# A change to a kernel

A Trainium2 kernel in Tile. Each change is traced through the code before it is run; then its result is given, and at the end why.

## The reference

~~~python
import numpy as np
def setup_inputs():
    batch, heads, seq, dim = (8, 12, 1024, 64)
    return {'Q': np.random.randn(batch, heads, seq, dim).astype(np.float32), 'K': np.random.randn(batch, heads, seq, dim).astype(np.float32), 'V': np.random.randn(batch, heads, seq, dim).astype(np.float32), 'stride': 64}
def reference(Q: np.ndarray, K: np.ndarray, V: np.ndarray, stride: int) -> np.ndarray:
    batch, heads, seq, dim = Q.shape
    scale = 1.0 / np.sqrt(dim)
    result = np.zeros_like(V)
    for i in range(seq):
        attend_positions = np.arange(0, seq, stride)
        q = Q[:, :, i:i + 1, :].copy()
        k = K[:, :, attend_positions, :].copy()
        v = V[:, :, attend_positions, :].copy()
        scores = np.einsum('bhqd,bhkd->bhqk', q, k) * scale
        weights = np.exp(scores - np.max(scores, axis=-1, keepdims=True))
        weights = weights / (np.sum(weights, axis=-1, keepdims=True) + 1e-10)
        result[:, :, i, :] = np.einsum('bhqk,bhkd->bhqd', weights, v)[:, :, 0, :]
    return result.astype(np.float32)
import numpy as _np_drawn
_drawn = setup_inputs
def setup_inputs():
    _np_drawn.random.seed(228257001)
    return _drawn()
~~~

## The kernel

This version passes the check below.

~~~python
import dataclasses
import math
from contextlib import ExitStack
import concourse.bass as bass
import concourse.tile as tile
from concourse import bass_utils, mybir
from concourse._compat import with_exitstack
FP32 = mybir.dt.float32
BF16 = mybir.dt.bfloat16
I16 = mybir.dt.int16
I32 = mybir.dt.int32
AF = mybir.ActivationFunctionType
ALU = mybir.AluOpType
def _ap_with(ap: bass.AP, new_ap, extra_offset: int = 0) -> bass.AP:
    return dataclasses.replace(
        ap, ap=[list(p) for p in new_ap], offset=ap.offset + extra_offset
    )
def _copy(nc, out: bass.AP, in_: bass.AP):
    sides = [
        mybir.BassSymbolicTensorAccessPattern(
            ap=side.ap, dtype=side.dtype, bass_ap=side,
            is_dma=True, for_custom_bir_dma=True,
        )
        for side in (in_, out)
    ]
    return nc.sync.add_instruction(
        mybir.InstDMACopy(
            name=nc.get_next_instruction_name(), engine=mybir.EngineType.SP,
            ins=sides[:1], outs=sides[1:], queue="qSPDynamicHW",
            mode="Copy",
        )
    )
class Program:
    ENGINES = ("PE", "DVE", "ACT", "POOL", "SP")
    def __init__(self, nc, tc):
        self.nc, self.tc, self.ops = nc, tc, []
        self.writer, self.readers = {}, {}
    def op(self, engine, fn, reads=(), writes=(), after=(), lane=None, gate=None, gates=(), looped=False, last=False):
        i = len(self.ops)
        deps, own = set(after), set()
        for k in reads:
            deps.add(self.writer.get(k))
            own.add(self.writer.get(k))
        for k in writes:
            deps.update(self.readers.get(k, ()))
            deps.add(self.writer.get(k))
            own.add(self.writer.get(k))
        deps.discard(None)
        for k in reads:
            self.readers.setdefault(k, []).append(i)
        for k in writes:
            self.writer[k], self.readers[k] = i, []
        self.ops.append(dict(
            engine=engine, fn=fn, lane=lane or engine, deps=deps, own=own,
            gate=gate, gates=gates, last=last, looped=looped,
        ))
        return i
    def plan(self):
        known = {e: {} for e in self.ENGINES}
        before = {e: {} for e in self.ENGINES}
        signals = set()
        carriers = {}
        for i, o in enumerate(self.ops):
            if o["gate"]:
                carriers.setdefault(o["gate"], []).append(i)
        def learn(e, d):
            for k, v in self.ops[d]["done"].items():
                known[e][k] = max(known[e].get(k, -1), v)
        for i, o in enumerate(self.ops):
            e, waits, gate_waits = o["engine"], [], list(o["gates"])
            for gate, n in o["gates"]:
                assert carriers[gate][n - 1] < i, (i, gate, n)
                learn(e, carriers[gate][n - 1])
            for d in sorted(o["deps"], reverse=True):
                p = self.ops[d]
                if p["lane"] == e and (e == "PE" or d not in o["own"]):
                    continue
                if known[e].get(p["lane"], -1) >= d:
                    continue
                assert not o["looped"], ("needs more gates", i, e, d, p["lane"])
                while d is not None and self.ops[d]["gate"]:
                    later = (j for j in range(d + 1, i) if self.ops[j]["lane"] == p["lane"])
                    d = next(later, None)
                if d is None:
                    raise AssertionError(("nothing behind the gate", i, e, p["gate"]))
                else:
                    waits.append(d)
                learn(e, d)
            o["waits"], o["gates"] = waits, gate_waits
            signals.update(waits)
            done = dict(known[e])
            if o["lane"] == e:
                for k, v in before[e].items():
                    done[k] = max(done.get(k, -1), v)
                before[e] = done
            done[o["lane"]] = i
            o["done"] = done
        counts = {}
        for i, o in enumerate(self.ops):
            transfer = o["lane"] != o["engine"]
            o["step"] = 16 if transfer else int(i in signals or o["engine"] == "PE" or o["last"])
            if o["gate"]:
                assert not transfer and i not in signals, (i, o)
                o["step"] = 0
            assert o["step"] or o["gate"] or not o["looped"], (i, o)
            if o["step"]:
                counts[o["lane"]] = counts.get(o["lane"], 0) + o["step"]
            o["count"] = counts.get(o["lane"], 0)
        return counts, list(carriers)
    def emit(self, loop, taken):
        nc = self.nc
        engines = {
            "PE": nc.tensor, "DVE": nc.vector, "ACT": nc.scalar,
            "POOL": nc.gpsimd, "SP": nc.sync,
        }
        counts, names = self.plan()
        sems = {lane: nc.alloc_semaphore(f"at_{lane}") for lane in counts}
        gates = {name: nc.alloc_semaphore(f"gate_{name}") for name in names}
        with self.tc.tile_critical(no_gpsimd_drain=True):
            for e in ("ACT", "DVE", "POOL"):
                engines[e].addr_align(128, max_nops=0)
            begun = False
            for o in self.ops:
                if o["looped"]:
                    if not begun:
                        loop(sems, gates)
                        begun = True
                    continue
                for gate, n in o["gates"]:
                    assert o["engine"] == "PE"
                    engines[o["engine"]].wait_ge(gates[gate], n - begun * taken.get(gate, 0))
                for d in o["waits"]:
                    p = self.ops[d]
                    engines[o["engine"]].wait_ge(sems[p["lane"]], p["count"])
                r = o["fn"]()
                if o["gate"]:
                    r.then_inc(gates[o["gate"]], 1)
                elif o["step"]:
                    r.then_inc(sems[o["lane"]], o["step"])
            nc.sync.wait_ge(sems["ACT"], counts["ACT"])
        stores = [(sems[lane], n) for lane, n in counts.items() if lane.startswith("out")]
        return stores, [*sems.values(), *gates.values()]
@with_exitstack
def kernel_body(
    ctx: ExitStack,
    tc: tile.TileContext,
    Q: bass.AP,
    K: bass.AP,
    V: bass.AP,
    stride: int,
    out: bass.AP,
):
    nc = tc.nc
    B, H, S, D = Q.shape
    NK = S // stride
    scale = 1.0 / math.sqrt(D)
    P = 128
    HG = 4
    NG = B * H // HG
    NC = NG // 2
    SD = S * D
    TURN = 2
    assert B * H == NG * HG and S == 1024 and D == 64 and NK == 16 and NG % TURN == 0
    QBUFS = 11
    OBUFS = 8
    RUN = 2
    sb = ctx.enter_context(tc.tile_pool(name="sb", bufs=1))
    ps = ctx.enter_context(tc.tile_pool(name="ps", bufs=1, space=bass.MemoryType.PSUM))
    edge = sb.tile([P, 32], FP32, name="edge")
    qn = [sb.tile([P, 32 * D], FP32, name=f"qn{i}") for i in range(QBUFS)]
    out_all = [sb.tile([P, RUN, 2, 16, D], FP32, name=f"out_sb{i}") for i in range(OBUFS // RUN)]
    out_sb = [out_all[i // RUN][:, i % RUN] for i in range(OBUFS)]
    k_raw = sb.tile([P, NC, D], FP32, name="k_raw")
    v_raw = sb.tile([P, NC, D], FP32, name="v_raw")
    qb = [sb.tile([P, 32 * D], BF16, name=f"qb{i}") for i in range(2)]
    qt = [sb.tile([P, 32 * D], BF16, name=f"qt{i}") for i in range(2)]
    k_bf = sb.tile([P, NC, D], BF16, name="k_bf")
    k_r = sb.tile([P, NC, D], BF16, name="k_r")
    v_bf = sb.tile([P, NC, D], BF16, name="v_bf")
    v_rep = sb.tile([P, NC, 2, D], BF16, name="v_rep")
    identity = sb.tile([P, P], BF16, name="identity")
    perm_v = sb.tile([P, 2, 2, 2, 2, NK], BF16, name="perm_v")
    s_sel = sb.tile([P, 4], BF16, name="s_sel")
    mask = sb.tile([P, 4, D], BF16, name="mask")
    k_t = sb.tile([P, NG, 2, 4 * NK], BF16, name="k_t")
    v_all = [sb.tile([P, 4, D], BF16, name=f"v_all{i}") for i in range(2)]
    top = [sb.tile([P, 32], FP32, name=f"top{i}") for i in range(2)]
    low = sb.tile([P, 32, NK], FP32, name="low")
    ex = [sb.tile([P, 32, NK], FP32, name=f"ex{i}") for i in range(2)]
    total = [sb.tile([P, 32], FP32, name=f"total{i}") for i in range(2)]
    rec = [sb.tile([P, 32], FP32, name=f"rec{i}") for i in range(2)]
    wt = [sb.tile([P, 32, NK], BF16, name=f"wt{i}") for i in range(2)]
    wb = [sb.tile([P, 8, D], BF16, name=f"wb{i}") for i in range(2)]
    sc_ps = [ps.tile([P, 512], FP32, name=f"sc{i}") for i in range(2)]
    tp_ps = [ps.tile([P, 8, D], BF16, name=f"tp{i}") for i in range(2)]
    o_ps = ps.tile([P, 4, 512], FP32, name="o")
    prog = Program(nc, tc)
    op = prog.op
    stored = {}
    def load(g):
        n = 32
        op("SP", lambda: _copy(
            nc, qn[g % QBUFS],
            _ap_with(Q, [[HG * SD // n, n], [1, HG * SD // n]], g * HG * SD),
        ), writes=[f"qn{g % QBUFS}{h}" for h in range(2)], lane=f"q{g % QBUFS}")
    kv_src = [[stride * D, P], [2 * HG * SD, NC], [1, D]]
    def load_rows(name, tile_, src, lane):
        op("SP", lambda: nc.sync.dma_start(tile_, _ap_with(src, kv_src)),
           writes=[name], lane=lane)
    load_rows("k_raw", k_raw, K, f"out{OBUFS - 2}")
    load(0)
    load_rows("v_raw", v_raw, V, f"out{OBUFS - 1}")
    for g in range(1, QBUFS):
        load(g)
    op("POOL", lambda: nc.gpsimd.memset(identity, 0.0), writes=["identity"])
    op("POOL", lambda: nc.gpsimd.affine_select(
        out=identity, in_=identity, compare_op=ALU.not_equal, fill=1.0, base=0,
        pattern=[[-1, P]], channel_multiplier=1,
    ), reads=["identity"], writes=["identity"])
    id_v = identity.rearrange("p (c b a k) -> p c b a k", c=2, b=2, a=2)
    for c in range(2):
        for a in range(2):
            op("POOL", lambda c=c, a=a: nc.gpsimd.tensor_copy(
                out=perm_v[:, c, a],
                in_=id_v[:, c, :, a].unsqueeze(1).to_broadcast([P, 2, 2, NK]),
            ), reads=["identity"], writes=[f"perm{c}{a}"])
    op("DVE", lambda: nc.vector.memset(k_t, 0.0),
       writes=[f"k_t{m}{c}{s}" for m in range(2) for c in range(2) for s in range(4)])
    op("DVE", lambda: nc.vector.tensor_reduce(
        out=s_sel, in_=identity.rearrange("p (h s k) -> p s h k", h=2, s=4),
        op=ALU.max, axis=mybir.AxisListType.XY,
    ), reads=["identity"], writes=["s_sel"])
    op("POOL", lambda: nc.gpsimd.tensor_copy(
        out=mask, in_=s_sel.unsqueeze(2).to_broadcast([P, 4, D])
    ), reads=["s_sel"], writes=["mask"])
    halves = (slice(0, 4), slice(4, NC))
    def key_rows(m):
        part = halves[m]
        op("ACT", lambda: nc.scalar.copy(k_bf[:, part], k_raw[:, part]),
           reads=["k_raw"], writes=[f"k_bf{m}"])
        op("DVE", lambda: nc.vector.transpose(
            k_r[:, part].rearrange("p n d -> p (n d)").bitcast(I32),
            k_bf[:, part].rearrange("p n d -> p (n d)").bitcast(I32),
        ), reads=[f"k_bf{m}"], writes=[f"k_r{m}"])
    def keys(m, c, h, engine):
        part = halves[m]
        src, dst = 32 * (2 * c + h // 2), 32 * h
        col = 32 * (h % 2) + NK * (h // 2)
        fn = {
            "DVE": nc.vector.tensor_copy, "POOL": nc.gpsimd.tensor_copy, "ACT": nc.scalar.copy,
        }[engine]
        op(engine, lambda: fn(
            k_t[dst : dst + 32, 2 * part.start + c : 2 * part.stop : 2, :, col : col + NK],
            k_r[src : src + 32, part].rearrange(
                "p n (a k f) -> p a n f k", a=2, f=2
            )[:, h % 2],
        ), reads=[f"k_r{m}"], writes=[f"k_t{m}{c}{h}"])
    def value_rows(n):
        rows = o_ps[:, 2 * n : 2 * n + 2, 0 : NC // 2 * D].rearrange("p c (n d) -> p c n d", d=D)
        def products():
            for c in range(2):
                r = nc.tensor.matmul(
                    rows[:, c], lhsT=perm_v[:, c].rearrange("p a i b k -> p (a i b k)"),
                    rhs=v_bf[:, 6 * n : 6 * n + 6], start=True, stop=True,
                )
            return r
        op("PE", products, reads=["v_bf"] + [f"perm{c}{a}" for c in range(2) for a in range(2)],
           writes=[f"o{n}"])
        op("ACT", lambda: nc.scalar.copy(
            v_rep[:, 6 * n : 6 * n + 6].rearrange("p n c d -> p c n d"), rows
        ), reads=[f"o{n}"], writes=[f"v_rep{n}"])
    def values(g):
        op("POOL", lambda: nc.gpsimd.tensor_tensor(
            out=v_all[g % 2], in0=mask,
            in1=v_rep[:, g // 2, g % 2].unsqueeze(1).to_broadcast([P, 4, D]), op=ALU.mult,
        ), reads=["mask", f"v_rep{g // 12}"], writes=[f"v{g % 2}"])
    half = 16 * D
    def cast(g, shared):
        q, b = qn[g % QBUFS], qb[g % 2]
        if shared:
            op("ACT", lambda: nc.scalar.copy(b[:, half:], q[:, half:]),
               reads=[f"qn{g % QBUFS}1"], writes=[f"qb{g % 2}1"])
            op("POOL", lambda: nc.gpsimd.tensor_copy(out=b[:, 0:half], in_=q[:, 0:half]),
               reads=[f"qn{g % QBUFS}0"], writes=[f"qb{g % 2}0"])
        else:
            op("POOL", lambda: nc.gpsimd.tensor_copy(out=b, in_=q),
               reads=[f"qn{g % QBUFS}{h}" for h in range(2)],
               writes=[f"qb{g % 2}{h}" for h in range(2)])
    def transpose(g):
        k_in = {0: "00", 1: "01", 8: "10", 9: "11"}.get(g)
        words = qt[g % 2].bitcast(I32)
        op("DVE", lambda: nc.vector.transpose(
            _ap_with(words, [words.ap[0], [1, 2], [D, 16], [2, 32]]), qb[g % 2].bitcast(I32),
        ), reads=[f"qb{g % 2}0", f"qb{g % 2}1"] + [f"k_t{k_in}{h}" for h in range(4) if k_in],
           writes=[f"qt{g % 2}"], gate="turned")
    def score_products(g, k):
        for i in range(8):
            for f in range(2):
                r = nc.tensor.matmul(
                    _ap_with(
                        sc_ps[g % 2], [sc_ps[g % 2].ap[0], [64, 2], [1, 32]],
                        extra_offset=128 * (i // 2) + 32 * (i % 2),
                    ),
                    lhsT=_ap_with(qt[g % 2], [qt[g % 2].ap[0], [2, P]], extra_offset=2 * P * i + f),
                    rhs=k_t[:, k, f], start=f == 0, stop=f == 1,
                )
        return r
    def scores(g, looped):
        op("PE", None if looped else lambda: score_products(g, g),
           reads=[f"qt{g % 2}"] + [f"k_t{int(g >= 8)}{g % 2}{h}" for h in range(4)],
           writes=[f"sc{g % 2}"], gates=[("turned", g + 1)], looped=looped)
    def largest(g):
        s = sc_ps[g % 2].rearrange("p (t k) -> p t k", k=NK)
        m = top[g % 2]
        op("DVE", lambda: nc.vector.tensor_reduce(
            out=m, in_=s, op=ALU.max, axis=mybir.AxisListType.X,
        ), reads=[f"sc{g % 2}"], writes=[f"top{g % 2}"])
        op("DVE", lambda: nc.vector.tensor_tensor(
            out=low, in0=s, in1=m.unsqueeze(2).to_broadcast([P, 32, NK]), op=ALU.subtract,
        ), reads=[f"sc{g % 2}", f"top{g % 2}"], writes=["low"])
    def raise_(g):
        op("ACT", lambda: nc.scalar.activation(
            out=ex[g % 2], in_=low, func=AF.Exp, bias=0.0, scale=scale,
        ), reads=["low"], writes=[f"ex{g % 2}"])
    def sums(g):
        op("DVE", lambda: nc.vector.tensor_reduce(
            out=total[g % 2], in_=ex[g % 2], op=ALU.add, axis=mybir.AxisListType.X,
        ), reads=[f"ex{g % 2}"], writes=[f"total{g % 2}"])
        op("DVE", lambda: nc.vector.reciprocal(rec[g % 2], total[g % 2]),
           reads=[f"total{g % 2}"], writes=[f"rec{g % 2}"])
    def weights(g):
        op("POOL", lambda: nc.gpsimd.tensor_tensor(
            out=wt[g % 2], in0=ex[g % 2],
            in1=rec[g % 2].unsqueeze(2).to_broadcast([P, 32, NK]), op=ALU.mult,
        ), reads=[f"ex{g % 2}", f"rec{g % 2}"], writes=[f"wt{g % 2}"], gate="weighted")
    def turn_products(g):
        for c in range(4):
            r = nc.tensor.transpose(
                tp_ps[g % 2][:, 2 * c : 2 * c + 2].rearrange("p a b -> p (a b)"),
                wt[g % 2][:, 8 * c : 8 * c + 8].rearrange("p t k -> p (t k)"), identity,
            )
        return r
    def turn(g, looped):
        op("PE", None if looped else lambda: turn_products(g),
           reads=[f"wt{g % 2}", "identity"], writes=[f"tp{g % 2}"], gates=[("weighted", g + 1)], looped=looped)
    def spread(g):
        op("ACT", lambda: nc.scalar.copy(wb[g % 2], tp_ps[g % 2]),
           reads=[f"tp{g % 2}"], writes=[f"wb{g % 2}"])
    def output_products(g, n):
        v = v_all[g % 2].rearrange("p s d -> p (s d)")
        for c in range(2 * n, 2 * n + 2):
            for u in range(2):
                for a in range(2):
                    rows = slice(64 * a, 64 * a + 64)
                    to = o_ps[rows]
                    r = nc.tensor.matmul(
                        _ap_with(
                            to, [to.ap[0], [128, 2], [256, 2], [1, D]],
                            extra_offset=512 * c + D * u,
                        ),
                        lhsT=wb[g % 2][rows, 2 * c + u], rhs=v[rows], start=True, stop=True,
                    )
        return r
    def outputs(g, n, looped):
        op("PE", None if looped else lambda: output_products(g, n),
           reads=[f"wb{g % 2}", f"v{g % 2}"], writes=[f"o{n}"],
           gates=[(f"free{n}", g + 1)], looped=looped)
    def free(g, n):
        op("ACT", lambda: nc.scalar.nop(),
           reads=[f"wb{g % 2}"] * (n == 0) + [f"out{(g - 1) % OBUFS}.{n}"] * (g > 0), gate=f"free{n}")
    def evict(g, n):
        to = out_sb[g % OBUFS].rearrange("p b (c x) d -> p c b (x d)", c=4)
        half = slice(2 * n, 2 * n + 2)
        op("ACT", lambda: nc.scalar.copy(
            to[:, half], o_ps[:, half].rearrange("p c (b x) -> p c b x", b=2)
        ), reads=[f"o{n}"], writes=[f"out{g % OBUFS}.{n}"],
           after=[stored[g - OBUFS]] if g >= OBUFS and not n else [], last=g == NG - 1 and n == 1)
    def send(g, n):
        o = out_sb[g % OBUFS]
        return _copy(
            nc,
            _ap_with(out, [[16 * D, P], [2 * SD, 2 * n], [1, 16 * D]], g * HG * SD),
            _ap_with(o, [o.ap[0], [1, 1], [1, 32 * n * D]]),
        )
    def store(g, n):
        both = range(g, g + n)
        sent = op("SP", lambda: send(g, n), lane=f"out{g % OBUFS}",
                  reads=[f"out{i % OBUFS}.{n}" for i in both for n in range(2)])
        stored.update((i, sent) for i in both)
    def first_keys(c):
        for h in range(4):
            keys(0, c, h, "DVE" if h >= 2 else "ACT")
    key_rows(0)
    key_rows(1)
    first_keys(0)
    cast(0, True)
    transpose(0)
    first_keys(1)
    scores(0, False)
    for h in range(4):
        keys(1, 0, h, "ACT")
    cast(1, True)
    largest(0)
    raise_(0)
    transpose(1)
    scores(1, False)
    op("ACT", lambda: nc.scalar.copy(v_bf, v_raw), reads=["v_raw"],
       writes=["v_bf"])
    cast(2, True)
    sums(0)
    weights(0)
    value_rows(0)
    values(0)
    value_rows(1)
    early = dict(
        cast=(0, 1, 2), transpose=(0, 1), scores=(0, 1), largest=(0,), raise_=(0,), sums=(0,),
        weights=(0,), values=(0,),
    )
    DEPTH = 4
    turns = (NG - DEPTH) // TURN
    ahead = 1
    def queue(g):
        for n in range(g + QBUFS + ahead if g else QBUFS, g + QBUFS + ahead + 1):
            if n < NG:
                load(n)
        first = g - g % RUN
        if g == NG - 2:
            store(g, 1)
        elif g == NG - 3 or g % RUN == RUN - 1 and g < NG - 1:
            store(first, g - first + 1)
    def at(i, stage, lag):
        g = i - lag
        looped = DEPTH <= i < DEPTH + turns * TURN
        if not 0 <= g < NG or g in early.get(stage, ()):
            return
        if stage == "keys":
            if 2 <= i <= 3:
                for h in range(2):
                    keys(1, 1, 2 * (i - 2) + h, "ACT")
        elif stage == "cast":
            cast(g, False)
        elif stage == "scores":
            scores(g, looped)
        elif stage == "turn":
            turn(g, looped)
        elif stage in ("outA", "outB"):
            outputs(g, int(stage[-1] == "B"), looped)
        elif stage in ("evA", "evB"):
            evict(g, int(stage[-1] == "B"))
        elif stage in ("frA", "frB"):
            free(g, int(stage[-1] == "B"))
        else:
            dict(transpose=transpose, sums=sums, weights=weights, largest=largest, spread=spread,
                 raise_=raise_, queue=queue, values=values)[stage](g)
    ORDER = "transpose0 keys0 cast-1 turn3 spread3 sums2 outA4 largest1 evA4 frA3 outB4 evB4 values3 scores0 queue4 raise_1 frB3 weights2".split()
    for i in range(1, NG + DEPTH):
        for step in ORDER:
            name = step.rstrip("-0123456789")
            at(i, name, int(step[len(name):]))
    def pe_stream(sems, gates):
        pe = nc.tensor
        done = sems["PE"]
        with pe.Fori(0, turns) as turn_:
            for j in range(TURN):
                pe.wait_ge(gates["weighted"], j + 2)
                turn_products(j + 1).then_inc(done, 1)
                for n in range(2):
                    pe.wait_ge(gates[f"free{n}"], j + 1)
                    output_products(j, n).then_inc(done, 1)
                pe.wait_ge(gates["turned"], j + 1 + DEPTH)
                score_products(j + DEPTH, turn_ * TURN + (j + DEPTH)).then_inc(done, 1)
            for name in ("turned", "weighted", "free0", "free1"):
                pe.sem_inc(gates[name], -TURN)
    taken = dict.fromkeys(("turned", "weighted", "free0", "free1"), turns * TURN)
    pending, sems = prog.emit(pe_stream, taken)
    with tc.tile_critical(sync_engine=mybir.EngineType.Pool, no_gpsimd_drain=True) as landed:
        for sem, n in pending:
            nc.gpsimd.wait_ge(sem, n)
        nc.clear_and_free_semaphores(sems)
    tc.no_sync_barrier()
    end = send(NG - 1, 1)
    tc.declare_no_dep(end.ins, landed, reason="waits for the older stores alone")
_INS = ['Q', 'K', 'V', 'stride']
_OUTS = [((8, 12, 1024, 64), 'float32')]
_NUMBERS = {'stride': 64}
def kernel(**inputs):
    import numpy as _np
    import concourse.bacc as _bacc
    import concourse.tile as _tile
    from concourse import mybir as _mybir
    from concourse.bass_utils import run_bass_kernel_spmd as _run
    nc = _bacc.Bacc("TRN2", target_bir_lowering=False, num_devices=1)
    arrays, args = {}, []
    for name in _INS:
        if name in _NUMBERS:
            args.append(_NUMBERS[name])
            continue
        a = _np.ascontiguousarray(inputs[name])
        if a.dtype.kind in "iu":
            a = a.astype(_np.int64)
        arrays[f"in_{name}_dram"] = a
        args.append(nc.dram_tensor(f"in_{name}_dram", a.shape, _mybir.dt.from_np(a.dtype), kind="ExternalInput").ap())
    for i, (shape, dtype) in enumerate(_OUTS):
        dt = _mybir.dt.from_np(_np.dtype(dtype))
        args.append(nc.dram_tensor(f"out_{i}_dram", shape, dt, kind="ExternalOutput").ap())
    with _tile.TileContext(nc) as tc:
        kernel_body(tc, *args)
    r = _run(nc, [arrays], core_ids=[0])
    got = tuple(r.results[0][f"out_{i}_dram"] for i in range(len(_OUTS)))
    return got[0]
~~~

## The check

Each version is built for the chip and then run in the instruction-level simulator with its race detector on. The run must end, and the outputs must be finite and agree with the reference within bounds. A version can fail by a data race, a semaphore race, a deadlock, NaN or inf, wrong values, a read of memory that it has not written, or a refusal by the build. The simulator fills memory that was never written with NaN and refuses most reads of bytes that still belong to an earlier tile. Tile gives a tile its slot at its first write; tiles of one tag take their slots in the order in which the code first writes them, while other ready work may be reordered; a deadlock over slots is found when the kernel is built. The race detector takes semaphore waits and drains, with what follows from them, as order. Queue order serves between TensorE's matmuls and transposes, except in the row-tile case below; on another engine it does not order a compute instruction's write after an earlier compute instruction's read, whatever the distance. It also counts as data races, when nothing orders them, two engines on one PSUM bank and 32-partition quadrant, reads included; two matmuls from different row tiles of one tiling mode into one bank and quadrant; and two Pool instructions in which different Q7 cores both read or both write the same 16 partitions, the cores being counted from each operand's start partition. A wait on an engine's compute instruction covers its earlier compute instructions. Most reads of SBUF or PSUM bytes last written under another tensor's name are refused, padding included.

## Change 1, to the kernel above

~~~diff
--- before.py
+++ after.py
@@ -35,7 +35,7 @@
     def __init__(self, nc, tc):
         self.nc, self.tc, self.ops = nc, tc, []
         self.writer, self.readers = {}, {}
-    def op(self, engine, fn, reads=(), writes=(), after=(), lane=None, gate=None, gates=(), looped=False, last=False):
+    def op(self, engine, fn, reads=(), writes=(), after=(), lane=None, gate=None, gates=(), times=1, looped=False, last=False):
         i = len(self.ops)
         deps, own = set(after), set()
         for k in reads:
@@ -52,7 +52,7 @@
             self.writer[k], self.readers[k] = i, []
         self.ops.append(dict(
             engine=engine, fn=fn, lane=lane or engine, deps=deps, own=own,
-            gate=gate, gates=gates, last=last, looped=looped,
+            gate=gate, gates=gates, times=times, last=last, looped=looped,
         ))
         return i
     def plan(self):
@@ -62,7 +62,7 @@
         carriers = {}
         for i, o in enumerate(self.ops):
             if o["gate"]:
-                carriers.setdefault(o["gate"], []).append(i)
+                carriers.setdefault(o["gate"], []).extend([i] * o["times"])
         def learn(e, d):
             for k, v in self.ops[d]["done"].items():
                 known[e][k] = max(known[e].get(k, -1), v)
@@ -107,7 +107,7 @@
                 counts[o["lane"]] = counts.get(o["lane"], 0) + o["step"]
             o["count"] = counts.get(o["lane"], 0)
         return counts, list(carriers)
-    def emit(self, loop, taken):
+    def emit(self, loop):
         nc = self.nc
         engines = {
             "PE": nc.tensor, "DVE": nc.vector, "ACT": nc.scalar,
@@ -127,14 +127,14 @@
                         begun = True
                     continue
                 for gate, n in o["gates"]:
-                    assert o["engine"] == "PE"
-                    engines[o["engine"]].wait_ge(gates[gate], n - begun * taken.get(gate, 0))
+                    assert o["engine"] == "PE" and not begun
+                    engines[o["engine"]].wait_ge(gates[gate], n)
                 for d in o["waits"]:
                     p = self.ops[d]
                     engines[o["engine"]].wait_ge(sems[p["lane"]], p["count"])
                 r = o["fn"]()
                 if o["gate"]:
-                    r.then_inc(gates[o["gate"]], 1)
+                    r.then_inc(gates[o["gate"]], o["times"])
                 elif o["step"]:
                     r.then_inc(sems[o["lane"]], o["step"])
             nc.sync.wait_ge(sems["ACT"], counts["ACT"])
@@ -182,7 +182,7 @@
     perm_v = sb.tile([P, 2, 2, 2, 2, NK], BF16, name="perm_v")
     s_sel = sb.tile([P, 4], BF16, name="s_sel")
     mask = sb.tile([P, 4, D], BF16, name="mask")
-    k_t = sb.tile([P, NG, 2, 4 * NK], BF16, name="k_t")
+    k_t = sb.tile([P, NG + 4, 2, 4 * NK], BF16, name="k_t")
     v_all = [sb.tile([P, 4, D], BF16, name=f"v_all{i}") for i in range(2)]
     top = [sb.tile([P, 32], FP32, name=f"top{i}") for i in range(2)]
     low = sb.tile([P, 32, NK], FP32, name="low")
@@ -190,7 +190,8 @@
     total = [sb.tile([P, 32], FP32, name=f"total{i}") for i in range(2)]
     rec = [sb.tile([P, 32], FP32, name=f"rec{i}") for i in range(2)]
     wt = [sb.tile([P, 32, NK], BF16, name=f"wt{i}") for i in range(2)]
-    wb = [sb.tile([P, 8, D], BF16, name=f"wb{i}") for i in range(2)]
+    wb_all = sb.tile([P, 2, 8, P], BF16, name="wb_all")
+    wb = [wb_all[:, i] for i in range(2)]
     sc_ps = [ps.tile([P, 512], FP32, name=f"sc{i}") for i in range(2)]
     tp_ps = [ps.tile([P, 8, D], BF16, name=f"tp{i}") for i in range(2)]
     o_ps = ps.tile([P, 4, 512], FP32, name="o")
@@ -225,7 +226,8 @@
                 in_=id_v[:, c, :, a].unsqueeze(1).to_broadcast([P, 2, 2, NK]),
             ), reads=["identity"], writes=[f"perm{c}{a}"])
     op("DVE", lambda: nc.vector.memset(k_t, 0.0),
-       writes=[f"k_t{m}{c}{s}" for m in range(2) for c in range(2) for s in range(4)])
+       writes=[f"k_t{c}{s}" for c in range(2) for s in range(4)])
+    op("POOL", lambda: nc.gpsimd.memset(v_all[1], 0.0), writes=["v1"])
     op("DVE", lambda: nc.vector.tensor_reduce(
         out=s_sel, in_=identity.rearrange("p (h s k) -> p s h k", h=2, s=4),
         op=ALU.max, axis=mybir.AxisListType.XY,
@@ -233,28 +235,24 @@
     op("POOL", lambda: nc.gpsimd.tensor_copy(
         out=mask, in_=s_sel.unsqueeze(2).to_broadcast([P, 4, D])
     ), reads=["s_sel"], writes=["mask"])
-    halves = (slice(0, 4), slice(4, NC))
-    def key_rows(m):
-        part = halves[m]
-        op("ACT", lambda: nc.scalar.copy(k_bf[:, part], k_raw[:, part]),
-           reads=["k_raw"], writes=[f"k_bf{m}"])
+    op("DVE", lambda: nc.vector.memset(wb_all, 0.0),
+       writes=[f"wb{i}{a}" for i in range(2) for a in range(2)])
+    def key_rows():
+        op("ACT", lambda: nc.scalar.copy(k_bf, k_raw), reads=["k_raw"], writes=["k_bf"])
         op("DVE", lambda: nc.vector.transpose(
-            k_r[:, part].rearrange("p n d -> p (n d)").bitcast(I32),
-            k_bf[:, part].rearrange("p n d -> p (n d)").bitcast(I32),
-        ), reads=[f"k_bf{m}"], writes=[f"k_r{m}"])
-    def keys(m, c, h, engine):
-        part = halves[m]
+            k_r.rearrange("p n d -> p (n d)").bitcast(I32),
+            k_bf.rearrange("p n d -> p (n d)").bitcast(I32),
+        ), reads=["k_bf"], writes=["k_r"])
+    def keys(c, h, engine):
         src, dst = 32 * (2 * c + h // 2), 32 * h
         col = 32 * (h % 2) + NK * (h // 2)
-        fn = {
-            "DVE": nc.vector.tensor_copy, "POOL": nc.gpsimd.tensor_copy, "ACT": nc.scalar.copy,
-        }[engine]
+        fn = {"DVE": nc.vector.tensor_copy, "ACT": nc.scalar.copy}[engine]
         op(engine, lambda: fn(
-            k_t[dst : dst + 32, 2 * part.start + c : 2 * part.stop : 2, :, col : col + NK],
-            k_r[src : src + 32, part].rearrange(
+            k_t[dst : dst + 32, c : NG : 2, :, col : col + NK],
+            k_r[src : src + 32].rearrange(
                 "p n (a k f) -> p a n f k", a=2, f=2
             )[:, h % 2],
-        ), reads=[f"k_r{m}"], writes=[f"k_t{m}{c}{h}"])
+        ), reads=["k_r"], writes=[f"k_t{c}{h}"])
     def value_rows(n):
         rows = o_ps[:, 2 * n : 2 * n + 2, 0 : NC // 2 * D].rearrange("p c (n d) -> p c n d", d=D)
         def products():
@@ -287,8 +285,12 @@
                reads=[f"qn{g % QBUFS}{h}" for h in range(2)],
                writes=[f"qb{g % 2}{h}" for h in range(2)])
     def transpose(g):
-        k_in = {0: "00", 1: "01", 8: "10", 9: "11"}.get(g)
+        k_in = {0: "0", 1: "1"}.get(g)
         words = qt[g % 2].bitcast(I32)
+        if g >= NG:
+            op("DVE", lambda: nc.vector.nop(), reads=["low"], writes=[f"qt{g % 2}"],
+               gate="turned")
+            return
         op("DVE", lambda: nc.vector.transpose(
             _ap_with(words, [words.ap[0], [1, 2], [D, 16], [2, 32]]), qb[g % 2].bitcast(I32),
         ), reads=[f"qb{g % 2}0", f"qb{g % 2}1"] + [f"k_t{k_in}{h}" for h in range(4) if k_in],
@@ -307,7 +309,7 @@
         return r
     def scores(g, looped):
         op("PE", None if looped else lambda: score_products(g, g),
-           reads=[f"qt{g % 2}"] + [f"k_t{int(g >= 8)}{g % 2}{h}" for h in range(4)],
+           reads=[f"qt{g % 2}"] + [f"k_t{g % 2}{h}" for h in range(4)],
            writes=[f"sc{g % 2}"], gates=[("turned", g + 1)], looped=looped)
     def largest(g):
         s = sc_ps[g % 2].rearrange("p (t k) -> p t k", k=NK)
@@ -329,6 +331,9 @@
         op("DVE", lambda: nc.vector.reciprocal(rec[g % 2], total[g % 2]),
            reads=[f"total{g % 2}"], writes=[f"rec{g % 2}"])
     def weights(g):
+        if g >= NG:
+            op("POOL", lambda: nc.gpsimd.nop(), writes=[f"wt{g % 2}"], gate="weighted")
+            return
         op("POOL", lambda: nc.gpsimd.tensor_tensor(
             out=wt[g % 2], in0=ex[g % 2],
             in1=rec[g % 2].unsqueeze(2).to_broadcast([P, 32, NK]), op=ALU.mult,
@@ -342,39 +347,41 @@
         return r
     def turn(g, looped):
         op("PE", None if looped else lambda: turn_products(g),
-           reads=[f"wt{g % 2}", "identity"], writes=[f"tp{g % 2}"], gates=[("weighted", g + 1)], looped=looped)
+           reads=[f"wt{g % 2}", "identity"], writes=[f"tp{g % 2}{a}" for a in range(2)], gates=[("weighted", g + 1)], looped=looped)
     def spread(g):
-        op("ACT", lambda: nc.scalar.copy(wb[g % 2], tp_ps[g % 2]),
-           reads=[f"tp{g % 2}"], writes=[f"wb{g % 2}"])
+        for a in range(2):
+            rows = slice(64 * a, 64 * a + 64)
+            op("ACT", lambda rows=rows: nc.scalar.copy(wb[g % 2][rows, :, rows], tp_ps[g % 2][rows]),
+               reads=[f"tp{g % 2}{a}"], writes=[f"wb{g % 2}{a}"])
     def output_products(g, n):
-        v = v_all[g % 2].rearrange("p s d -> p (s d)")
         for c in range(2 * n, 2 * n + 2):
             for u in range(2):
-                for a in range(2):
-                    rows = slice(64 * a, 64 * a + 64)
-                    to = o_ps[rows]
-                    r = nc.tensor.matmul(
-                        _ap_with(
-                            to, [to.ap[0], [128, 2], [256, 2], [1, D]],
-                            extra_offset=512 * c + D * u,
-                        ),
-                        lhsT=wb[g % 2][rows, 2 * c + u], rhs=v[rows], start=True, stop=True,
-                    )
+                r = nc.tensor.matmul(
+                    _ap_with(
+                        o_ps, [o_ps.ap[0], [128, 2], [256, 2], [1, D]],
+                        extra_offset=512 * c + D * u,
+                    ),
+                    lhsT=wb[g % 2][:, 2 * c + u],
+                    rhs=v_all[g % 2].rearrange("p s d -> p (s d)"), start=True, stop=True,
+                )
         return r
-    def outputs(g, n, looped):
-        op("PE", None if looped else lambda: output_products(g, n),
-           reads=[f"wb{g % 2}", f"v{g % 2}"], writes=[f"o{n}"],
-           gates=[(f"free{n}", g + 1)], looped=looped)
-    def free(g, n):
-        op("ACT", lambda: nc.scalar.nop(),
-           reads=[f"wb{g % 2}"] * (n == 0) + [f"out{(g - 1) % OBUFS}.{n}"] * (g > 0), gate=f"free{n}")
+    def outputs(g, n):
+        op("PE", None, reads=[f"wb{g % 2}0", f"wb{g % 2}1", f"v{g % 2}"], writes=[f"o{n}"],
+           gates=[(f"free{n}", g + 2)], looped=True)
     def evict(g, n):
         to = out_sb[g % OBUFS].rearrange("p b (c x) d -> p c b (x d)", c=4)
         half = slice(2 * n, 2 * n + 2)
+        plain = g >= NG - 1 - 2 * n
+        ready = [f"wb{(g + 1) % 2}0", f"wb{(g + 1) % 2}1"] * (n == 0)
         op("ACT", lambda: nc.scalar.copy(
             to[:, half], o_ps[:, half].rearrange("p c (b x) -> p c b x", b=2)
-        ), reads=[f"o{n}"], writes=[f"out{g % OBUFS}.{n}"],
-           after=[stored[g - OBUFS]] if g >= OBUFS and not n else [], last=g == NG - 1 and n == 1)
+        ), reads=[f"o{n}"] + ready, writes=[f"out{g % OBUFS}.{n}"],
+           after=[stored[g - OBUFS]] if g >= OBUFS and not n else [],
+           gate=None if plain else f"free{n}", last=g == NG - 1 and n == 1)
+        if plain:
+            free([f"out{g % OBUFS}.{n}"], n)
+    def free(reads, n):
+        op("ACT", lambda: nc.scalar.nop(), reads=reads, gate=f"free{n}")
     def send(g, n):
         o = out_sb[g % OBUFS]
         return _copy(
@@ -387,37 +394,34 @@
         sent = op("SP", lambda: send(g, n), lane=f"out{g % OBUFS}",
                   reads=[f"out{i % OBUFS}.{n}" for i in both for n in range(2)])
         stored.update((i, sent) for i in both)
-    def first_keys(c):
-        for h in range(4):
-            keys(0, c, h, "DVE" if h >= 2 else "ACT")
-    key_rows(0)
-    key_rows(1)
-    first_keys(0)
+    key_rows()
+    for h in range(4):
+        keys(0, h, "DVE" if h >= 2 else "ACT")
     cast(0, True)
     transpose(0)
-    first_keys(1)
+    for h in range(4):
+        keys(1, h, "ACT")
     scores(0, False)
-    for h in range(4):
-        keys(1, 0, h, "ACT")
     cast(1, True)
     largest(0)
     raise_(0)
     transpose(1)
     scores(1, False)
-    op("ACT", lambda: nc.scalar.copy(v_bf, v_raw), reads=["v_raw"],
-       writes=["v_bf"])
+    op("ACT", lambda: nc.scalar.copy(v_bf, v_raw), reads=["v_raw"], writes=["v_bf"])
     cast(2, True)
     sums(0)
     weights(0)
     value_rows(0)
     values(0)
     value_rows(1)
+    for n in range(2):
+        free([f"v_rep{n}"], n)
     early = dict(
         cast=(0, 1, 2), transpose=(0, 1), scores=(0, 1), largest=(0,), raise_=(0,), sums=(0,),
         weights=(0,), values=(0,),
     )
     DEPTH = 4
-    turns = (NG - DEPTH) // TURN
+    turns = (NG + 2) // TURN
     ahead = 1
     def queue(g):
         for n in range(g + QBUFS + ahead if g else QBUFS, g + QBUFS + ahead + 1):
@@ -430,30 +434,32 @@
             store(first, g - first + 1)
     def at(i, stage, lag):
         g = i - lag
-        looped = DEPTH <= i < DEPTH + turns * TURN
-        if not 0 <= g < NG or g in early.get(stage, ()):
+        if g in early.get(stage, ()):
             return
-        if stage == "keys":
-            if 2 <= i <= 3:
-                for h in range(2):
-                    keys(1, 1, 2 * (i - 2) + h, "ACT")
-        elif stage == "cast":
+        if stage == "transpose" and 0 <= g < NG + 4:
+            transpose(g)
+        elif stage == "scores" and 0 <= g < NG + 4:
+            scores(g, True)
+        elif stage == "weights" and 0 <= g < NG + 2:
+            weights(g)
+        elif stage == "turn" and 0 <= g < NG + 2:
+            turn(g, True)
+        elif stage in ("outA", "outB") and -1 <= g < NG + 1:
+            outputs(g, int(stage == "outB"))
+        elif stage == "spread" and 0 <= g < NG:
+            spread(g)
+        elif stage in ("evA", "evB") and g == -1:
+            n = int(stage == "evB")
+            free([f"o{n}"] + ["wb00", "wb01"] * (1 - n), n)
+        elif stage in ("evA", "evB") and 0 <= g < NG:
+            evict(g, int(stage == "evB"))
+        elif stage == "cast" and 0 <= g < NG:
             cast(g, False)
-        elif stage == "scores":
-            scores(g, looped)
-        elif stage == "turn":
-            turn(g, looped)
-        elif stage in ("outA", "outB"):
-            outputs(g, int(stage[-1] == "B"), looped)
-        elif stage in ("evA", "evB"):
-            evict(g, int(stage[-1] == "B"))
-        elif stage in ("frA", "frB"):
-            free(g, int(stage[-1] == "B"))
-        else:
-            dict(transpose=transpose, sums=sums, weights=weights, largest=largest, spread=spread,
-                 raise_=raise_, queue=queue, values=values)[stage](g)
-    ORDER = "transpose0 keys0 cast-1 turn3 spread3 sums2 outA4 largest1 evA4 frA3 outB4 evB4 values3 scores0 queue4 raise_1 frB3 weights2".split()
-    for i in range(1, NG + DEPTH):
+        elif 0 <= g < NG and stage in stages:
+            stages[stage](g)
+    stages = dict(sums=sums, largest=largest, raise_=raise_, queue=queue, values=values)
+    ORDER = "transpose0 cast-1 turn3 spread3 sums2 outA4 largest1 evA4 outB4 evB4 values3 scores0 weights2 raise_1 queue4".split()
+    for i in range(1, NG + 5):
         for step in ORDER:
             name = step.rstrip("-0123456789")
             at(i, name, int(step[len(name):]))
@@ -462,17 +468,16 @@
         done = sems["PE"]
         with pe.Fori(0, turns) as turn_:
             for j in range(TURN):
-                pe.wait_ge(gates["weighted"], j + 2)
-                turn_products(j + 1).then_inc(done, 1)
+                pe.wait_ge(gates["turned"], j + 3)
+                score_products(j, turn_ * TURN + (j + 2)).then_inc(done, 1)
+                pe.wait_ge(gates["weighted"], j + 1)
+                turn_products(j).then_inc(done, 1)
                 for n in range(2):
                     pe.wait_ge(gates[f"free{n}"], j + 1)
-                    output_products(j, n).then_inc(done, 1)
-                pe.wait_ge(gates["turned"], j + 1 + DEPTH)
-                score_products(j + DEPTH, turn_ * TURN + (j + DEPTH)).then_inc(done, 1)
+                    output_products(j + 1, n).then_inc(done, 1)
             for name in ("turned", "weighted", "free0", "free1"):
                 pe.sem_inc(gates[name], -TURN)
-    taken = dict.fromkeys(("turned", "weighted", "free0", "free1"), turns * TURN)
-    pending, sems = prog.emit(pe_stream, taken)
+    pending, sems = prog.emit(pe_stream)
     with tc.tile_critical(sync_engine=mybir.EngineType.Pool, no_gpsimd_drain=True) as landed:
         for sem, n in pending:
             nc.gpsimd.wait_ge(sem, n)
~~~

### Trace

1. Hunks in order.
- `op`/`plan`/`emit`: `times` (always 1); `taken` goes; a gate wait outside the loop asserts `not begun`.
- `k_t` grows to 28 groups; `wb` becomes two views of `wb_all` [128,2,8,128].
- New memsets: `v_all[1]` (Pool), `wb_all` (DVE). `key_rows` and `keys` cover all 12 chunks at once.
- `transpose(g>=24)` is a DVE nop on gate `turned`; `weights(g>=24)` is a Pool nop on gate `weighted`.
- `spread` is two 64-partition copies; `output_products` uses 128-row matmuls into `o_ps`.
- `evict` carries gate `free{n}` unless `plain`; `free` takes its reads.
- `turns` = 13; new `at`, `ORDER` and PE loop.

2. SBUF bytes per partition: edge 128, qn 90112, out 65536, k_raw/v_raw 6144, qb/qt 16384, k_bf/k_r/v_bf 4608, v_rep 3072, identity 256, perm_v 512, s_sel 32, mask 512, k_t 7168, v_all 1024, top 256, low 2048, ex 4096, total/rec 512, wt 2048, wb_all 4096. The sum is 208544 against about 208 KiB = 212992; it fits.

3. Operands and values. `wb[g % 2][rows, :, rows]` and `tp_ps[g % 2][rows]` are both [64,8,64], starting at partition 0 or 64. The off-diagonal blocks stay zero from `memset(wb_all, 0.0)`, so one 128-row matmul equals the two former 64-row ones. The output reaches column 512c + 64 + 128 + 256 + 63 = 512c + 511, one bank. `k_t[.., c : NG : 2, ..]` has 12 groups, matching n = 12 of `k_r`; groups 24 to 27 are zero from the memset, and the largest loop index is 12·2 + 3 = 27.

4. Does the loop match the plan? Plan order of looped PE ops: scores 2 (i=2), turn 0, outA −1, outB −1, scores 3 (i=3), up to turn 25 and out 24 (i=28). The loop with s = 2·turn_ + j = 0..25 runs scores s+2, turn s, outputs s−1 (parity j+1). With −2 per trip the cumulative waits are `turned` s+3 = g+1, `weighted` s+1 = g+1, `free` s+1 = g+2. Carriers: `turned` 28, `weighted` 26; `free{n}` has #1 the early nop, #2 the g=−1 nop, #(g+3) for `evict(g)`, 26 in all. The counts agree and no wait is left unmet.

5. Plan assertions. turn g writes `tp`, read by spread g−2 (i=g+1); outA g−2 already learned `evict(g-3,0)`, later on ACT. outputs g reads `v`, written by values g (i=g+3), which precedes weights g+1 in ORDER, learned by turn g+1. A store behind a gated `evict(g,1)` moves on to `raise_(g+3)`, which exists for g ≤ 20; `plain = g >= NG - 1 - 2 * n` covers g ≥ 21. None of these fires. Note that `done[o["lane"]] = i` credits a nop with all earlier work of its lane.

6. First trip. outputs −1 reads `wb[1]` and `v_all[1]`, both memset; the order comes through transpose 2 and weights 0, real instructions later on the same engines. It overwrites `o_ps` after gate #1, whose nop reads `v_rep{n}` and so waits for the ACT copy. The g=−1 nop reads `o0`, `wb00`, `wb01`, which orders spread 0 before outputs 0 and turn 2. values 1 and spread 1 wait on PE counts past outputs −1. The start is ordered.

7. Is a nop a completion signal? The Trainium skill, PSUM — Partial Sum Buffer, states that a nop runs on the sequencer, which waits only for earlier instructions to be dispatched, so its increment can fire while they are in flight. Each nop that signals earlier work therefore needs a covering wait or an explicit drain before it on its engine.
- ACT: `free([f"out{g % OBUFS}.{n}"], n)` reads what the plain evict wrote; that dependency is in `own`, so it waits on the ACT semaphore.
- DVE: nop 24 has `reads=["low"]`, so it waits for the subtract of largest 22, issued after transpose 23 and the last reader of `sc_ps[0]`. Nop 25 waits for largest 23 likewise. Both hold.

8. The Pool nop: `op("POOL", lambda: nc.gpsimd.nop(), writes=[f"wt{g % 2}"], gate="weighted")`, with no reads. Pool's tail is values 22, weights 23 (i=25), values 23, nop 24 (i=26), nop 25 (i=27).
- Nop 24 depends on turn 22 (reader of `wt0`) and weights 22 (writer).
- values 23 depends on outB 21, which lies after turn 22 on PE, and on values 21, known through it. It emits one PE wait and no Pool wait.
- After that wait Pool knows turn 22 and weights 22, so nop 24 emits no wait at all.
- Nothing on Pool's path to the nop waits for weights 23.

9. Consequence for the gate. `weighted` stands at cumulative 23 after weights 22. In trip `turn_`=11, j=1, `pe.wait_ge(gates["weighted"], j + 1)` asks for cumulative 24 before turn 23 reads `wt[1]`. The intended increment is that of weights 23 at completion. weights 23 waits for sums 23 on DVE; outB 21 precedes turn 23 on PE, so the wait of values 23 can be met already. The sequencer can then dispatch weights 23 and values 23 and run the nop, whose +1 also brings the count to 24. Two unordered increments can meet this wait, and if the nop's does, turn 23 reads `wt[1]` while it is being written.

10. A second consequence. outputs 23 reads `v_all[1]`, written by values 23; the plan's only link is turn 24's gate, carried by nop 24. Another path? ACT last learns of Pool at `raise_(23)`, whose wait behind gated weights 21 moves to values 21; DVE has no dependency reaching values 23. This read is unordered, and it comes after turn 23 and turn 24 in PE order. For g ≤ 22 the carrier is a real `tensor_tensor`, so middle trips are ordered.

11. The end. PE now runs outputs 24 and its last `sem_inc` after ACT's final evict, and Pool later clears the semaphores. What orders the two critical sections is not traced here.

12. Weighing. Space, shapes, counts and the first and middle trips hold. The Pool nop 24 carries no wait on weights 23 or values 23. The first fault met is the `weighted` wait of turn 23, which either of two increments can satisfy; the unordered read of `wt[1]` follows from it and could be the one reported, and that of `v_all[1]` comes later, through turn 24's gate. A pass would need the check's rule that a wait covers an engine's earlier instructions to extend to a nop, against the skill's statement. The forecast is a semaphore race, with a data race second.

Verdict before the run: it fails with a semaphore race (chance of passing: 27 in 100).

### Result

The version failed with a semaphore race.

~~~text
SemaphoreRace: PE (I-307) waits for semaphore $121 gate_weighted >= 2, which can be met by Pool (I-961) (incremented it to 2) and also by Pool (I-979) (incremented it to 3): on hardware the wait may pass after either.
~~~

## Trying a fix

Steps 8 and 9 find this fault: at PE I-307, turn 23's `gate_weighted >= 2`, Pool I-961 is weights 23 (to 2) and I-979 is nop 24 (to 3). Reading `v1` makes nop 24 wait for values 23, behind weights 23, also closing step 10's gap.

~~~diff
--- before.py
+++ after.py
@@ -333,5 +333,6 @@
     def weights(g):
         if g >= NG:
-            op("POOL", lambda: nc.gpsimd.nop(), writes=[f"wt{g % 2}"], gate="weighted")
+            op("POOL", lambda: nc.gpsimd.nop(), reads=["v1"], writes=[f"wt{g % 2}"],
+               gate="weighted")
             return
         op("POOL", lambda: nc.gpsimd.tensor_tensor(
~~~

values 23 is ungated and in `own`, so `plan` gives it a semaphore step and nop 24 waits for it. That covers weights 23 and orders `v_all[1]` before turn 24. Gate counts and space stay the same. Nop 25 follows nop 24 only in sequencer order, as DVE nops 26 and 27 follow nop 25; a detector that rejects this, or the unexamined clearing after the longer PE loop, could still fail it. A pass is likelier. Chance of passing: 75 in 100.

The patched version passed the check.

The pass confirms the wait on values 23: it cures the fault on both `wt[1]` and `v_all[1]`, though the patched version was not run on a chip. Nop order on one sequencer was accepted. "DVE nops 26 and 27 follow nop 25" only in sequencer order is false for 27: it waits for scores 25, whose gate counts nop 25.

## Why change 1 failed

The Trainium skill, PSUM — Partial Sum Buffer, decides the case: a nop runs on the sequencer once earlier instructions are dispatched, so its increment is no completion signal unless a wait or an explicit drain before it supplies one. In the passing kernel every `weighted` increment sat on a `tensor_tensor` and came at its completion. By the same page a chip could be harmed (not run): turn 23 could transpose an unfinished `wt[1]` and spoil group 23's output.

The trace in hindsight. Steps 8 and 9 decided it.

Step 10 has a false detail: "ACT last learns of Pool at `raise_(23)`, whose wait behind gated weights 21 moves to values 21". Spread 21 has already learned weights 21 through turn 21, so `raise_(23)` emits no Pool wait, and ACT later learns weights 22 and 23 through spread 22 and 23. Its conclusion holds, since weights 23 precedes values 23.

Step 11 left open what orders the two sections; the patched version keeps that ending, so the simulator accepts it. Step 12's doubt is settled: the checker does not let a nop's increment cover earlier instructions by itself. The patched version still uses the nop, with a wait in front of it.

To carry over. When a change pads a pipeline's tail with a nop that increments a counted semaphore, check that waits on the nop's path put its increment after the completion of the earlier engine instructions that carry the count, or after the wait that those increments meet. Check also that they put it after every write, and every read of what the waiter overwrites, for which the waiter has no other order. Where they do not, give the nop such a wait, or put the increment on a later compute instruction or a drain of that engine, so that it comes at completion.
